# A change to a kernel

A Trainium2 kernel in raw Bass. Each change is traced through the code before it is run; then its result is given, and at the end why.

## The inputs

From the reference program:

~~~python
D_MODEL = 1024
BATCH = 1
SEQ = 512
DEPTH = 2
DEC_BATCH = 8
DEC_SEQ = 1
PAST_LEN = 1024
PAGE_SIZE = 128
N_HEADS = 16
HEAD_DIM = D_MODEL // N_HEADS
N_KV_HEADS = 4
GROUP = N_HEADS // N_KV_HEADS
ROPE_FRACTION = 4
ROPE_THETA = 500000.0
N_IDX_HEADS = 8
IDX_DIM = 64
TOPK_MAX = 256
D_FF = 2816
CONV_W = 3
Q_BLOCK = 128
N_MIXERS = 2
N_A_LAYERS = (DEPTH + 1) // 2
N_B_LAYERS = DEPTH // 2
EPS = 1e-6
FORGET_BIAS_MEAN = 4.0
QKV_COLS = (N_HEADS + 2 * N_KV_HEADS) * HEAD_DIM
IN_A_COLS = QKV_COLS + N_IDX_HEADS * IDX_DIM + IDX_DIM + N_IDX_HEADS
IN_B_COLS = QKV_COLS + N_HEADS
A_SPLITS = (N_HEADS * HEAD_DIM, (N_HEADS + N_KV_HEADS) * HEAD_DIM, QKV_COLS,
            QKV_COLS + N_IDX_HEADS * IDX_DIM, QKV_COLS + N_IDX_HEADS * IDX_DIM + IDX_DIM)
B_SPLITS = (N_HEADS * HEAD_DIM, (N_HEADS + N_KV_HEADS) * HEAD_DIM, QKV_COLS)
kernel_name = 'hybrid_dsa_fox_convffn_adaln_step'
~~~

The reference program's inputs, by name, type and shape:

~~~text
x_prompt: float32 [1, 512, 1024]
x_sample: float32 [8, 1, 1024]
cache_k_a: float32 [1, 80, 128, 4, 64]
cache_v_a: float32 [1, 80, 128, 4, 64]
cache_kidx_a: float32 [1, 80, 128, 64]
cache_k_b: float32 [1, 80, 128, 4, 64]
cache_v_b: float32 [1, 80, 128, 4, 64]
cache_logf_b: float32 [1, 80, 128, 16]
state_conv: float32 [2, 8, 2, 2816]
page_table: int32 [8, 8]
c_prompt: float32 [1, 1024]
c_sample: float32 [8, 1024]
w_ada: float32 [2, 1024, 6144]
b_ada: float32 [2, 6144]
g_mix: float32 [2, 1024]
g_ffn: float32 [2, 1024]
w_in_a: float32 [1, 1024, 2120]
w_o_a: float32 [1, 1024, 1024]
w_in_b: float32 [1, 1024, 1552]
b_f: float32 [1, 16]
w_o_b: float32 [1, 1024, 1024]
w_up: float32 [2, 1024, 5632]
conv_w: float32 [2, 3, 2816]
conv_b: float32 [2, 2816]
w_down: float32 [2, 2816, 1024]
g_final: float32 [1024]
~~~

## The kernel

This version passes the check below. Parts that the changes do not touch are left out, as marked.

~~~python
from contextlib import ExitStack
import numpy as np
import concourse.bass as bass
from concourse import mybir
F32 = mybir.dt.float32
F32R = mybir.dt.float32r
I32 = mybir.dt.int32
ALU = mybir.AluOpType
ACT = mybir.ActivationFunctionType
AX = mybir.AxisListType
ds = bass.ds
P = 128
D = 1024
SEQ = 512
NS = 8
TOK = SEQ + NS
HT = TOK // 2
KC = D // P
NH, NKV, HD = 16, 4, 64
# ... lines 20 to 26 left out
DEPTH = 2
# ... lines 28 to 38 left out
NADA = 6 * D // P
CC = 9
PC = 256
R = 4
HK = 4
# ... lines 44 to 47 left out
K_D8 = K_D16 + 8
K_E16 = K_D8 + 8
K_E8 = K_E16 + 128
# ... lines 51 to 69 stand in the diff
            ("K1", [(s, W) for s in (0, 1)], 4),
            ("V1", [(s, W) for s in (2, 3, 0, 1)], 2),
            ("o1", [(s, W) for s in (2, 3, 0, 1)], 1),
            ("up1h", [(s, W) for s in (2, 3)], 1),
            ("up1", [(s, W) for s in (0, 1, 2, 3)], 5),
# ... lines 75 to 81 stand in the diff
    for name, body, turns in SECTIONS:
        val, per_f, per_v = value[name in GATHERED], [0] * R, [0] * R
        for s, inc in body:
# ... lines 85 to 94 left out
def fill(sec, i, j):
    body, f0, v0, per_f, per_v = RING[sec]
    s = body[j][0]
    nf = sum(1 for t, _ in body[:j] if t == s)
    nv = sum(inc for t, inc in body[:j + 1] if t == s)
    return s, i * per_f[s] + (f0[s] + nf), i * per_v[s] + (v0[s] + nv)
# ... lines 101 to 110 left out
def used(sec, i, j, h=1):
# ... lines 112 to 116 left out
def build(nc, I, O):
    with ExitStack() as ctx:
# ... lines 119 to 121 left out
        def S(name):
            if name not in sems:
                sems[name] = ctx.enter_context(nc.semaphore(name))
            return sems[name]
        ps = ctx.enter_context(nc.psum_tensor("ps", [P, 8, 512], F32))
        def pair(p, rows=P, lo=0):
            return ps[lo:lo + rows, 2 * p:2 * p + 2, 0:HT]
        const = sb("const", [P, K_N])
# ... lines 130 to 142 left out
        hH = sb("hH", [P, KC, TOK], F32R)
        hL = sb("hL", [P, KC, TOK], F32R)
        wH = sb("wH", [P, 2, HK, PC], F32R)
        wL = sb("wL", [P, 2, HK, PC], F32R)
        cT = sb("cT", [P, KC, 32])
        vT = sb("vT", [P, 40])
        badaT = sb("badaT", [P, DEPTH * NADA])
        cwT = sb("cwT", [P, FC, 40])
        cs0 = sb("cs0", [P, DEPTH, FC, NS])
        ada = sb("ada", [P, DEPTH * NADA, CC])
        modA = sb("modA", [P, KC, CC])
        sq = sb("sq", [P, 2, TOK])
        rt = sb("rt", [P, TOK])
        bfb = sb("bfb", [P, NH])
        small = sb("small", [P, 64])
# ... lines 158 to 180 left out
        OT = part(KC * TOK).rearrange("p (k t) -> p k t", k=KC)
# ... lines 182 to 197 left out
        iqT = OT
        ikT = part(TOK)
        sc = raw.rearrange("p b t -> p (b t)")
        sc = sc[:, 0:3 * SEQ].rearrange("p (t c) -> p t c", t=3)
        relu = fm.rearrange("p b t -> p (b t)")[:, 0:3 * SEQ].rearrange("p (b c) -> p b c", b=3)
# ... lines 203 to 241 left out
        def panel_ready(pe, sec, i, j):
            s, _, full = fill(sec, i, j)
            pe.wait_ge(S(full_name(sec, s)), full)
            return s
        def panel_used(ins, s):
            ins.then_inc(S(f"ring_free{s}"), 1)
        def slot_free(sp, sec, i, j):
            s, before, _ = fill(sec, i, j)
            sp.wait_ge(S(f"ring_free{s}"), before)
            return s
        def panel_view(s, cols=PC):
            return ring[:, s, :].rearrange("p (k c) -> p k c", c=PC)[:, :, 0:cols]
# ... lines 254 to 272 left out
        def phase_end(eng, me):
            phase_n[me] += 1
            eng.drain().then_inc(S(f"phase_{me}"), 1)
            for e in ENG:
                if e != me:
                    eng.wait_ge(S(f"phase_{e}"), phase_n[me])
        def settle(dve, n=0):
            dve.memset(scrap[0:1, n:n + 1], 0.0)
        def load_panel(sp, sec, i, j, w, k0, nk, c0, cols=PC):
# ... lines 282 to 287 stand in the diff
        def gather_rows(pool, out, cache, b):
            rows = cache.rearrange("g (u n) c -> (g u) (n c)", n=NPG)
            return pool.indirect_dma_start(out=out, out_offset=None, in_=rows,
                                           in_offset=bass.IndirectOffsetOnAxis(ap=idx[:, b:b + 1], axis=0))
        def gather_logf(pool, b):
            s = fill("logf", 0, 0)[0]
            gather_rows(pool, ring[:, s, b * P:b * P + P], I["cache_logf_b"], b).then_inc(S(full_name("logf", s)), 16)
        @block.sync
        def _(sp):
            sp.dma_start(cload[0:1, :], I["c_prompt"]).then_inc(S("in_vec"), 16)
            sp.dma_start(cload[1:CC, :], I["c_sample"]).then_inc(S("in_vec"), 16)
            sp.dma_start(vrow[0:DEPTH * NADA, :], I["b_ada"].rearrange("l (m p) -> (l m) p", p=P)).then_inc(S("in_vec"), 16)
            for n, g in enumerate(("g_mix", "g_ffn")):
                sp.dma_start(vrow2[16 * n:16 * n + 16, :], I[g].rearrange("l (m p) -> (l m) p", p=P)).then_inc(S("in_vec"), 16)
            sp.dma_start(vrow2[32:40, :], I["g_final"].rearrange("(m p) -> m p", p=P)).then_inc(S("in_vec"), 16)
            sp.dma_start(const[:, :], I["const"]).then_inc(S("in_const"), 16)
            with sp.Fori(0, 2) as i:
                for j in range(4):
                    load_panel(sp, "ada0a", i, j, I["w_ada"][0], 0, KC, (i * 4 + j) * PC)
            wa = I["w_in_a"][0]
# ... lines 308 to 322 stand in the diff
                    load_panel(sp, f"q{l}", i, 0, w_in, 0, KC, i * PC)
                for j in range(4):
# ... lines 325 to 333 stand in the diff
        def split_high(act, sec, i, j, h, nk=HK, cols=PC):
            s, _, full = fill(sec, i, j)
            if h == 0:
                act.wait_ge(S(full_name(sec, s)), full)
            act.wait_ge(S("w_used"), half_no(sec, i, j, h) + 1)
            act.activation(wH[:, h, 0:nk, 0:cols], panel_view(s)[:, HK * h:HK * h + nk, 0:cols], ACT.Copy).then_inc(S("w_hi"), 1)
        def split_low(eng, sec, i, j, h, nk=HK, cols=PC, sem="w_lo"):
            s, _, _ = fill(sec, i, j)
            eng.wait_ge(S("w_hi"), half_no(sec, i, j, h) + 1)
            eng.tensor_tensor(wL[:, h, 0:nk, 0:cols], panel_view(s)[:, HK * h:HK * h + nk, 0:cols],
                              wH[:, h, 0:nk, 0:cols].bitcast(F32), ALU.subtract).then_inc(S(sem), 1)
        def half_ready(pe, sec, i, j, h):
            s, _, _ = fill(sec, i, j)
# ... lines 347 to 403 stand in the diff
            elif n:
                eng.wait_ge(S(f"dn{n // 2 - 1}_free"), 4 + kc + 1)
        def pe_rms(pe, n, tiles=range(KC)):
            x_done(pe, n, 4)
            for kc in tiles:
                pe.wait_ge(S("rms_sq"), n * KC + kc + 1)
                for half in range(2):
                    ins = pe.matmul(ps[:, half, 0:HT], ones[:, :], sq[:, kc % 2, half * HT:half * HT + HT],
                                    start=(kc == 0), stop=(kc == KC - 1))
                ins.then_inc(S("rms_sum"), 1)
        def act_rms(act, n):
            for kc in range(KC):
                if n in NEXT and kc in (2, 6):
                    split_high(act, NEXT[n], 0, 0, kc // 4)
# ... lines 418 to 420 left out
                act.activation(sq[:, kc % 2, :], xT[:, kc, :], ACT.Square).then_inc(S("rms_sq"), 1)
            act.activation(scrap2[0:1, :], epsc[0:1, :], ACT.Sqrt)
            act.wait_ge(S("rms_sum"), n * KC + KC)
            act.activation(v520(rt[:, :]), pair(0), ACT.Sqrt, bias=epsc[:, 0:1], scale=1.0 / D).then_inc(S("rms_rt"), 1)
        def dve_rms(dve, n):
# ... lines 426 to 429 left out
            dve.reciprocal(rt[:, :], rt[:, :]).then_inc(S("rms_ri"), 1)
            dve.wait_ge(S("rms_ri"), n + 1)
        def normed(eng, n, kc):
            eng.tensor_tensor(hT[:, kc, :], xT[:, kc, :], rt[:, :], ALU.mult).then_inc(S("rms_t"), 1)
        def pool_normed(pool, n):
            pool.wait_ge(S("rms_ri"), n + 1)
            for kc in range(KC):
                normed(pool, n, kc)
        def act_mod(act, n, shift):
            for kc in range(KC + 1):
# ... lines 440 to 445 left out
                if kc >= 1:
                    act.wait_ge(S("rms_v"), n * KC + kc)
                    act.wait_ge(S("rms_s"), n * KC + kc)
                    act.activation(hH[:, kc - 1, :], hT[:, kc - 1, :], ACT.Copy).then_inc(S("rms_hi"), 1)
        def pool_mod(pool, n, shift):
            pool.wait_ge(S("rms_mod"), n + 1)
            for kc in range(KC):
                hs = hT[:, kc, SEQ:TOK]
                pool.wait_ge(S("rms_t"), n * KC + kc + 1)
                in_turn(pool, pool.tensor_tensor(hs, hs, modA[:, kc, 1:CC], ALU.mult))
                pool.tensor_tensor(hs, hs, shift[:, kc, 1:CC], ALU.add).then_inc(S("rms_s"), 1)
        def dve_gain(dve, n, scale, gain):
            dve.scalar_tensor_tensor(out=modA[:, :, :], in0=scale, scalar=1.0, in1=gain.unsqueeze(2).to_broadcast([P, KC, CC]),
# ... lines 459 to 465 stand in the diff
                    dve.tensor_tensor(hL[:, kc - 2, :], hT[:, kc - 2, :], hH[:, kc - 2, :].bitcast(F32), ALU.subtract)\
                        .then_inc(S("rms_lo"), 1)
# ... lines 468 to 488 left out
        def pe_head(pe, l):
            tag, sec = f"hd{l}", f"head{l}"
            T = TILES[l]
# ... lines 492 to 518 left out
        def act_head(act, l):
            tag = f"hd{l}"
            T = TILES[l]
            def tok_major(t):
# ... lines 523 to 525 left out
                big, new, c0 = {"k": (ktok, knew, P * (t % 2)), "v": (Vt, vnew, P * (t % 2)),
# ... lines 527 to 529 left out
                act.activation(dst, ps[0:NS, 7, 0:rows], ACT.Copy).then_inc(S(f"{tag}_tok"), 1)
            sec = f"head{l}"
            for t in range(len(T) + 2):
                if t < len(T):
                    pn, m0, rows, _ = T[t]
# ... lines 535 to 537 left out
                    act.wait_ge(S("w_used"), used(sec, 0, pn))
# ... lines 539 to 547 left out
                    act.activation(v520(raw[0:rows, t % 3, :]), pair(t % 2, rows), ACT.Copy).then_inc(S(f"{tag}_raw"), 1)
# ... lines 549 to 554 left out
            for src, new, name in ((ktok, knew, "k"), (Vt, vnew, "v")):
                act.dma_start(O[f"{name}_{x}_p"].rearrange("(t p) c -> p t c", p=P), src).then_inc(S("stores"), 16)
                act.dma_start(O[f"{name}_{x}_s"], new[0:NS, :]).then_inc(S("stores"), 16)
# ... lines 558 to 560 left out
        def dve_head(dve, l):
            tag = f"hd{l}"
            T = TILES[l]
            ch = Chain(dve)
            for t in range(len(T)):
# ... lines 566 to 584 left out
                dve.tensor_tensor(fm[0:rows, t % 3, :], sq[0:rows, 0, :], sq[0:rows, 1, :], ALU.add).then_inc(S(f"{tag}_fm"), 1)
        def pool_head(pool, l):
            tag = f"hd{l}"
            T = TILES[l]
# ... lines 589 to 608 left out
        def pe_score(pe):
            def turn(b):
                s = panel_ready(pe, "kidx", b // 2, b % 2)
# ... lines 612 to 615 left out
            def dots(b):
                pe.wait_ge(S("sk_qz"), b + 1)
                pe.wait_ge(S("sk_evac"), 1 + b * 2 + 2)
                for c in range(2):
                    ins = pe.matmul(ps[:, 6 + c, :], iqz[0:HD, b % 2, :], ikb[0:HD, c * 512:c * 512 + 512], start=False, stop=False)
# ... lines 621 to 640 stand in the diff
            pe.wait_ge(S("sk_rs"), 3)
            pe.wait_ge(S("sk_iwbd"), 1)
# ... lines 643 to 645 left out
        def act_score(act):
            def keys(b):
                if b == 0:
                    act.wait_ge(S("stores"), 16 * STORES[0])
                s, before, _ = fill("kidx", b // 2, b % 2)
                act.wait_ge(S(f"ring_free{s}"), before + 1)
                act.wait_ge(S("sk_dots"), 1 + b)
# ... lines 653 to 666 stand in the diff
                act.activation(by_token(Rsb)[:, 4 * c:4 * c + 4, :], ps[0:64, 6 + c, :].rearrange("p (n k) -> p n k", n=4), ACT.Relu)\
                    .then_inc(S("sk_rs"), 1)
            act.wait_ge(S("sk_new"), 1)
            act.activation(Rsb[:, PAST:PAST + 1], small[0:64, 0:1], ACT.Relu).then_inc(S("sk_rs"), 1)
        def pool_score(pool):
            in_turn(pool, pool.memset(iqz[0:HD, :, 64:P], 0.0))
            pool.tensor_copy(iqall[0:HD, 0:64].rearrange("p (b h) -> p h b", h=NIH), iqT[0:HD, :, SEQ:TOK]).then_inc(S("pl_iq"), 1)
            pool.wait_ge(S("pl_iq"), 1)
            for i in range(4):
                for j in range(2):
                    gather(pool, "kidx", i, j, I["cache_kidx_a"], i * 2 + j, HD)
                for j in range(2):
                    pool.wait_ge(S("sk_dots"), 1 + (i * 2))
                    pool.tensor_tensor(iqz[0:HD, j, 0:64], iqall[0:HD, 0:64], colmask8[:, ds(i * 2 + j, 1), :].rearrange("p o c -> p (o c)"),
                                       ALU.mult).then_inc(S("sk_qz"), 1)
        def dve_score(dve):
# ... lines 683 to 685 left out
            for u in range(3 * NIH):
                qt, h = u // NIH + 1, u % NIH
                w = (qt + 1) * P
                dve.wait_ge(S("sc_relu"), u + 1)
                iw = ikw[:, qt, HD + h:HD + h + 1]
                if h == 0:
                    ins = dve.tensor_scalar(sc[:, qt - 1, 0:w], relu[:, u % 3, 0:w], iw, None, ALU.mult)
                else:
                    ins = dve.scalar_tensor_tensor(out=sc[:, qt - 1, 0:w], in0=relu[:, u % 3, 0:w], scalar=iw,
                                                   in1=sc[:, qt - 1, 0:w], op0=ALU.mult, op1=ALU.add)
                ins.then_inc(S("sc_acc"), 1)
                dve.wait_ge(S("sc_acc"), u + 1)
                if h == NIH - 1:
                    ch.link(dve.tensor_tensor(sc[:, qt - 1, 0:w], sc[:, qt - 1, 0:w], const[:, K_CAU + SEQ - w:K_CAU + SEQ], ALU.add))
            dve.wait_ge(S("sk_iwt"), 1)
            dve.tensor_copy(iwbd[0:64, :], ps[0:64, 2, 0:NS]).then_inc(S("sk_iwbd"), 1)
# ... lines 702 to 707 stand in the diff
        def dve_topk(dve):
            ch = Chain(dve)
# ... lines 710 to 716 stand in the diff
                dve.tensor_scalar(maskP[:, qt, 0:w], sc[:, qt - 1, 0:w], 0.5 * TAKEN, NEG, ALU.is_gt, ALU.mult)
        def act_logf(act):
# ... lines 719 to 724 left out
            act.activation(e, e, ACT.Ln, bias=ones[:, 0:1]).then_inc(S("lf_act"), 1)
# ... lines 726 to 754 left out
        def pe_logf(pe):
            tri = const[:, K_TRI:K_TRI + 896]
            slot, before, _ = fill("logf", 0, 0)
            pe.wait_ge(S(f"ring_free{slot}"), before + 1)
# ... lines 759 to 777 left out
        def pe_qpart(pe, sec, i, n, part):
# ... lines 779 to 788 left out
            if kc == HK - 1:
                if t == 1:
                    ins.then_inc(S("w_used"), 1)
# ... lines 792 to 798 left out
        def pe_units(pe, l, g, n, nxt):
            K = HD + GR
            pe.wait_ge(S("at_q"), n * 2 + 3)
            for u in range(NU + 5):
                if u < NU:
# ... lines 804 to 807 left out
                    pe.matmul(ps[:, u % 2, 0:w], qst[0:K, hh, qt * P:qt * P + P],
                              kaug[0:K, ds(g, 1), 0:w].rearrange("p o t -> p (o t)"), start=True, stop=True).then_inc(S("at_s"), 1)
# ... lines 810 to 841 left out
        def pe_attn(pe, l):
            n0 = l * NKV
# ... lines 844 to 866 left out
        def act_attn(act, l):
            n0 = l * NKV
# ... lines 869 to 905 left out
        def dve_attn(dve, l):
            n0 = l * NKV
# ... lines 908 to 983 left out
        def pool_attn(pool, l):
            for j in range(2):
                gather(pool, f"K{l}", 0, j, I[f"cache_k_{'ab'[l]}"], j, PC)
            for g in range(NKV):
                n, half = g + l * NKV, 64 * (g % 2)
# ... lines 989 to 1047 left out
        def act_samp(act, l):
            with act.Fori(0, 4) as i:
                for j in range(2):
                    b = i * 2 + j
                    slot, before, _ = fill(f"K{l}", i, j)
                    act.wait_ge(S("sp_qk"), 1 + b + 8 * l)
                    for c in range(4):
# ... lines 1055 to 1058 left out
                        act.activation(KT[:, c, 0:512], ps[:, c, :], ACT.Copy).then_inc(S("sp_kt"), 1)
# ... lines 1060 to 1062 left out
            act.activation(ssm[:, 4:5], ssm[:, 0:1], ACT.Exp, bias=ssm[:, 2:3], scale=SCALE).then_inc(S("sp_e"), 1)
            act.wait_ge(S("sp_ptr"), 1 + l)
            act.activation(PTs.rearrange("p (a j) c -> p a (j c)", a=2), ps[:, 0:2, :], ACT.Copy).then_inc(S("sp_pts"), 1)
            act.activation(pnT[0:NS, :], ps[0:NS, 2, 0:P], ACT.Copy).then_inc(S("sp_pts"), 1)
            for h in range(2):
                act.activation(hH[:, HK * h:HK * h + HK, 0:SEQ], OT[:, HK * h:HK * h + HK, 0:SEQ], ACT.Copy).then_inc(S("o_hi"), 1)
        def pool_samp(pool, l):
            K, V = (I[f"cache_{x}_{'ab'[l]}"] for x in "kv")
# ... lines 1071 to 1090 left out
        def o_low(dve, l, n, cols):
            k = slice(0, KC) if n == 2 else slice(HK * n, HK * n + HK)
            dve.wait_ge(S("o_hi"), 3 * l + n + 1)
            dve.tensor_tensor(hL[:, k, cols], OT[:, k, cols], hH[:, k, cols].bitcast(F32), ALU.subtract).then_inc(S("o_lo"), 1)
# ... lines 1095 to 1145 left out
        def act_out(act, l):
            act.activation(hH[:, :, SEQ:TOK], OT[:, :, SEQ:TOK], ACT.Copy).then_inc(S("o_hi"), 1)
# ... lines 1148 to 1150 left out
        def dve_out(dve, l):
            ch = Chain(dve)
            o_low(dve, l, 2, slice(SEQ, TOK))
            for j in range(5):
                if j < 4:
                    for h in range(2):
                        split_low(dve, f"o{l}", 0, j, h)
                if j >= 1:
                    dve.wait_ge(S("w_used"), used(f"o{l}", 0, j - 1))
                    for m in (2 * j - 2, 2 * j - 1):
                        residual(dve, ch.link, l, 2, m, m % 4).then_inc(S(f"o{l}_res"), 1)
                        dve.wait_ge(S(f"o{l}_res"), m + 1)
        def pe_up(pe, l):
# ... lines 1164 to 1172 stand in the diff
                    two(tag, i, q, i * 2 + (1 + q))
            pe.wait_ge(S("up_acv"), 2 + l * FC + FC)
            pe.wait_ge(S("up_bfree"), l * FC + FC + 2)
            pe.wait_ge(S("up_afree"), l * FC + FC + 2)
# ... lines 1177 to 1182 left out
        def act_up(act, l):
            tag = f"up{l}"
            def out(f, t):
# ... lines 1186 to 1189 left out
                act.activation(v520(aS[:, t, 2:2 + TOK]), pair(2 * t), ACT.Copy).then_inc(S("up_afree"), 1)
                act.wait_ge(S("up_afree"), f + (l * FC + 3))
                cw = cwT[:, fr, :].rearrange("p o c -> p (o c)")
                act.activation(cvA[:, t, 0:SEQ], aS[:, t, 0:SEQ], ACT.Identity, scale=cw[:, 20 * l + 16:20 * l + 17],
                               bias=cw[:, 20 * l + 19:20 * l + 20]).then_inc(S("up_c1"), 1)
# ... lines 1195 to 1197 left out
            def two(sec, i, q, k, nxt):
                for h in range(2):
                    split_high(act, sec, i, 2 * q + 1, h)
                act.wait_ge(S("w_used"), used(sec, i, 2 * q))
# ... lines 1202 to 1209 stand in the diff
                two(tag, i, 0, i * 2 + 1, (tag, i, 2))
                two(tag, i, 1, i * 2 + 2, (tag, i + 1, 0))
            act_group(act, l, 0, 0, 0)
            for q in range(NCV):
                n = min(4, FC - 4 * q)
                act.wait_ge(S("up_cvt"), l * NCV + q + 1)
                act.activation(cvrow[0:10, 4 * q * P:(4 * q + n) * P], ps[0:10, 6 + q % 2, 0:n * P], ACT.Copy).then_inc(S("up_cvo"), 1)
# ... lines 1217 to 1219 left out
            act.dma_start(O["conv_s"][l, :, 0, :], I["state_conv"][l, :, 1, :]).then_inc(S("stores"), 16)
        def dve_up(dve, l):
# ... lines 1222 to 1234 left out
            def gates(done, k):
                dve.wait_ge(S("w_used"), done)
# ... lines 1237 to 1254 left out
        def pool_up(pool, l):
            tag = f"up{l}"
            def tile(f, t):
                pool.wait_ge(S("up_c1"), l * FC + f + 1)
                pool.tensor_copy(acv[:, ds(f, 1), :].rearrange("p o c -> p (o c)"), aS[:, t, SEQ:SEQ + 10]).then_inc(S("up_acv"), 1)
# ... lines 1260 to 1282 left out
        def act_group(act, l, i, n, h):
            g0, nk = GROUPS[n][0] + HK * h, halves_of(n)[h][1]
            if i == 0:
                act.wait_ge(S("up_bfree"), l * FC + 2 + g0 + nk)
            act.activation(hH[:, HK * h:HK * h + nk, :], gT[:, g0:g0 + nk, :], ACT.Copy).then_inc(S("g_hi"), 1)
        def dve_group(dve, l, i, n, h):
            g0, nk = GROUPS[n][0] + HK * h, halves_of(n)[h][1]
# ... lines 1290 to 1302 left out
        def dve_down(dve, l):
            tag = f"dn{l}"
            dve_group(dve, l, 0, 0, 0)
            def sums(i, q):
                dve.wait_ge(S("w_used"), used(tag, i, 4 + q))
# ... lines 1308 to 1328 left out
        def _(pe):
# ... lines 1330 to 1347 left out
            pe.wait_ge(S("pr_tab"), 1)
            pe.matmul(ps[:, 1, 256:256 + NS], const[0:NPG, K_E16:K_E16 + P], tablef[:, :], start=True, stop=True).then_inc(S("pr_pages"), 1)
# ... lines 1350 to 1369 stand in the diff
                pe_attn(pe, l)
                phase_end(pe, "pe")
# ... lines 1372 to 1374 left out
                pe_rms(pe, 2 * l + 1, range(HK, KC))
                pe_up(pe, l)
                pe_down(pe, l)
                pe_rms(pe, 2 * l + 2, range(HK, KC))
            phase_end(pe, "pe")
            for n in range(FIN_GROUPS):
                t, half = n // 2, n % 2
# ... lines 1382 to 1391 left out
        def _(act):
            act.dma_start(xload, I["x_prompt"][0].rearrange("(t p) d -> p t d", p=P)).then_inc(S("in_x"), 16)
            act.dma_start(xsload[0:NS, :], I["x_sample"].rearrange("b o d -> (b o) d")).then_inc(S("in_x"), 16)
            for l in range(DEPTH):
                act.dma_start(crow[20 * l:20 * l + 16, :], I["state_conv"][l].rearrange("b w f -> (b w) f")).then_inc(S("in_conv"), 16)
                act.dma_start(crow[20 * l + 16:20 * l + 19, :], I["conv_w"][l]).then_inc(S("in_conv"), 16)
                act.dma_start(crow[20 * l + 19:20 * l + 20, :], I["conv_b"][l:l + 1, :]).then_inc(S("in_conv"), 16)
            act.dma_start(table[:, :], I["page_table"].rearrange("b j -> j b"), allow_slow_non_contiguous=True).then_inc(S("in_table"), 16)
            act.dma_start(bfb[:, :], I["b_f"].partition_broadcast(P)).then_inc(S("in_bf"), 16)
            act.wait_ge(S("pr_vec"), 1)
            act.wait_ge(S("pr_cz"), 1)
            act.activation(cT[:, :, 0:CC], ps[:, 0, 0:KC * CC].rearrange("p (k c) -> p k c", k=KC), ACT.Silu).then_inc(S("pr_silu"), 1)
            act.activation(badaT[:, :], ps[:, 1, 0:96], ACT.Copy)
            act.activation(vT[:, :], ps[:, 1, 96:136], ACT.Copy)
            for kc in range(KC):
                act.wait_ge(S("pr_x"), kc + 1)
                act.activation(xT[:, kc, 0:SEQ], ps[:, 2 + 2 * (kc % 2), :], ACT.Copy).then_inc(S("pr_xe"), 1)
                act.activation(xT[:, kc, SEQ:TOK], ps[:, 3 + 2 * (kc % 2), 0:NS], ACT.Copy).then_inc(S("pr_xe"), 1)
            act.wait_ge(S("pr_cw"), 1)
            for h in range(2):
                act.activation(cwT[:, 11 * h:11 * h + 11, :], ps[:, 6 + h, 0:440].rearrange("p (k c) -> p k c", k=11), ACT.Copy)\
# ... lines 1413 to 1436 stand in the diff
                act_attn(act, l)
                phase_end(act, "act")
# ... lines 1439 to 1442 left out
                act_mod(act, 2 * l + 1, ada[:, base + 3 * KC:base + 4 * KC, :])
# ... lines 1444 to 1451 left out
            for n in range(FIN_GROUPS):
                t, half = n // 2, n % 2
                act.wait_ge(S("fi_t"), n + 1)
                if t < QT:
                    if t >= 2 and half == 0:
                        act.wait_ge(S(f"fi_out{t % 2}"), 16 * (t // 2))
                    act.activation(ytok[:, t % 2, half * 512:half * 512 + 512], ps[:, n % 4, :], ACT.Copy).then_inc(S("fi_y"), 1)
# ... lines 1459 to 1461 left out
                else:
                    act.activation(ysam[0:NS, half * 512:half * 512 + 512], ps[0:NS, n % 4, :], ACT.Copy).then_inc(S("fi_y"), 1)
# ... lines 1464 to 1470 left out
        def _(dve):
# ... lines 1472 to 1475 left out
            dve.memset(cT[:, :, :], 0.0).then_inc(S("pr_cz"), 1)
# ... lines 1477 to 1481 left out
            for l in range(DEPTH):
# ... lines 1483 to 1486 left out
                u = sq[:, 0, 0:FC * NS].rearrange("p (k c) -> p k c", k=FC)
# ... lines 1488 to 1493 left out
            for h in range(2):
                split_low(dve, "head0", 0, 0, h)
# ... lines 1496 to 1505 stand in the diff
                    dve.wait_ge(S("in_bf"), 16)
                dve_head(dve, l)
# ... lines 1508 to 1515 stand in the diff
                dve_attn(dve, l)
                phase_end(dve, "dve")
# ... lines 1518 to 1520 left out
                dve_gain(dve, 2 * l + 1, ada[:, base + 4 * KC:base + 5 * KC, :], vT[:, 16 + 8 * l:24 + 8 * l])
# ... lines 1522 to 1531 left out
        def _(pool):
# ... lines 1533 to 1539 left out
            pool_normed(pool, 0)
            phase_end(pool, "pool")
# ... lines 1542 to 1549 stand in the diff
                else:
                    in_turn(pool, pool.memset(kaug[64:68, :, 0:SEQ], 0.0))
                pool.dma_start(qst[HD:HD + GR, :, 0:SEQ], I["hsel"]).then_inc(S("in_hsel"), 16)
                pool.wait_ge(S("in_hsel"), 16 * (l + 1))
                pool_mod(pool, 2 * l, ada[:, base:base + KC, :])
# ... lines 1555 to 1557 left out
                    for b in range(NS):
                        gather_logf(pool, b)
# ... lines 1560 to 1566 stand in the diff
                pool_samp(pool, l)
                phase_end(pool, "pool")
                for t in range(2):
                    pool.memset(aS[:, t, 0:2], 0.0)
                pool_mod(pool, 2 * l + 1, ada[:, base + 3 * KC:base + 4 * KC, :])
# ... lines 1572 to 1574 left out
def _constants():
# ... lines 1576 to 1578 left out
    half = HD // 4 // 2
# ... lines 1580 to 1614 left out
def kernel(**inputs):
# ... lines 1616 to 1618 left out
    arrays, I, O = {}, {}, {}
    def give(name, a):
        a = np.ascontiguousarray(a)
        arrays[f"in_{name}"] = a
        I[name] = nc.dram_tensor(f"in_{name}", a.shape, mybir.dt.from_np(a.dtype), kind="ExternalInput").ap()
# ... lines 1624 to 1628 left out
    const, hsel = _constants()
    give("const", const)
    give("hsel", hsel)
    for name, shape, _ in _OUTS:
        O[name] = nc.dram_tensor(f"out_{name}", shape, F32, kind="ExternalOutput").ap()
# ... lines 1634 to 1636 left out
~~~

## The check

Each version is built for the chip and then run in the instruction-level simulator with its race detector on. The run must end, and the outputs must be finite and agree with the reference within bounds. A version can fail by a data race, a semaphore race, a deadlock, NaN or inf, wrong values, a read of memory that it has not written, or a refusal by the build. The simulator fills memory that was never written with NaN and refuses most reads of bytes that still belong to an earlier tile. The race detector takes semaphore waits and drains, with what follows from them, as order. Queue order serves between TensorE's matmuls and transposes, except in the row-tile case below; on another engine it does not order a compute instruction's write after an earlier compute instruction's read, whatever the distance. It also counts as data races, when nothing orders them, two engines on one PSUM bank and 32-partition quadrant, reads included; two matmuls from different row tiles of one tiling mode into one bank and quadrant; and two Pool instructions in which different Q7 cores both read or both write the same 16 partitions, the cores being counted from each operand's start partition. A wait on an engine's compute instruction covers its earlier compute instructions. Most reads of SBUF or PSUM bytes last written under another tensor's name are refused, padding included.

## Change 1, to the kernel above

~~~diff
--- before.py
+++ after.py
@@ -51,19 +51,22 @@
 K_B16 = K_E8 + 64
 K_SUM = K_B16 + 1
 K_N = K_SUM + CC
+NSC = 18
+NUP = 8 + NSC
 W = 16
 SECTIONS = [("ada0a", [(s, W) for s in (0, 1, 2, 3)], 2),
             ("head0", [(s, W) for s in (0, 1, 2, 3, 0)], 1),
             ("kidx", [(s, W) for s in (1, 2)], 4),
-            ("ada0b", [(s, W) for s in (3, 0, 1, 2)], 4),
+            ("ada0b", [(s, W) for s in (3, 0)], NSC // 2),
             ("q0", [(3, W)], 4),
             ("K0", [(s, W) for s in (1, 2)], 4),
             ("V0", [(s, W) for s in (3, 0, 1, 2)], 2),
             ("o0", [(s, W) for s in (3, 0, 1, 2)], 1),
             ("up0h", [(s, W) for s in (3, 0)], 1),
-            ("up0", [(s, W) for s in (1, 2, 3, 0)], 5),
-            ("dn0", [(s, W) for s in (1, 2, 3, 0, 1, 2)], 2),
-            ("ada1", [(s, W) for s in (3, 0, 1, 2)], 6),
+            ("ada1h", [(s, W) for s in (1, 2)], 1),
+            ("up0", [(s, W) for s in (3, 0, 3, 0)], 5),
+            ("ada1", [(s, W) for s in (1, 2, 1, 2)], 5),
+            ("dn0", [(s, W) for s in (3, 0, 1, 2, 3, 0)], 2),
             ("head1", [(s, W) for s in (3, 0, 1)], 1),
             ("logf", [(2, W * NS)], 1),
             ("q1", [(3, W)], 4),
@@ -75,7 +78,7 @@
             ("dn1", [(s, W) for s in (0, 1, 2, 3, 0, 1)], 2)]
 GROUPS = [(0, FC - 16), (FC - 16, 8), (FC - 8, 8)]
 GATHERED = ("kidx", "K0", "V0", "logf", "K1", "V1")
-DIRECT = ("ada0a", "ada0b", "ada1")
+DIRECT = ("ada0a", "ada0b", "ada1h", "ada1")
 def _ring_counts():
     fills, out = [1] * R, {}
     value = {True: [0] * R, False: [0] * R}
@@ -282,6 +285,8 @@
             s = slot_free(sp, sec, i, j)
             src = w.rearrange("(k p) c -> p k c", p=P)[:, k0:k0 + nk, ds(c0, cols)]
             sp.dma_start(panel_view(s, cols)[:, 0:nk, :], src).then_inc(S(f"ring_full{s}"), 16)
+        def load_ada(sp, sec, i, j, n):
+            load_panel(sp, sec, i, j, I["w_ada"][n // (NADA // 2)], 0, KC, n % (NADA // 2) * PC)
         def gather(pool, sec, i, j, cache, b, cols):
             s = slot_free(pool, sec, i, j)
             gather_rows(pool, ring[:, s, 0:NPG * cols], cache, b).then_inc(S(full_name(sec, s)), 16)
@@ -308,15 +313,11 @@
             IQ0, IK0 = QKV, QKV + NIH * HD
             for j, (c0, cols) in enumerate(((NH * HD, PC), (NH * HD + PC, PC), (IK0, 72), (IQ0, PC), (IQ0 + PC, PC))):
                 load_panel(sp, "head0", 0, j, wa, 0, KC, c0, cols)
-            with sp.Fori(0, 4) as i:
-                for j in range(4):
-                    load_panel(sp, "ada0b", i, j, I["w_ada"][0], 0, KC, (i * 4 + j) * PC + 2 * D)
+            for x in range(NSC):
+                load_ada(sp, "ada0b", x // 2, x % 2, 8 + x)
             for l in range(DEPTH):
                 w_in = wa if l == 0 else I["w_in_b"][0]
                 if l == 1:
-                    with sp.Fori(0, 6) as i:
-                        for j in range(4):
-                            load_panel(sp, "ada1", i, j, I["w_ada"][1], 0, KC, (i * 4 + j) * PC)
                     for j, (c0, cols) in enumerate(((NH * HD, PC), (NH * HD + PC, PC), (QKV, NH))):
                         load_panel(sp, "head1", 0, j, w_in, 0, KC, c0, cols)
                 with sp.Fori(0, NKV) as i:
@@ -325,9 +326,15 @@
                     load_panel(sp, f"o{l}", 0, j, I[f"w_o_{'ab'[l]}"][0], 0, KC, j * PC)
                 for j in range(2):
                     load_panel(sp, f"up{l}h", 0, j, I["w_up"][l], 0, KC, j * FF)
+                if l == 0:
+                    for j in range(2):
+                        load_ada(sp, "ada1h", 0, j, NUP + j)
                 with sp.Fori(0, 5) as i:
                     for j in range(4):
                         load_panel(sp, f"up{l}", i, j, I["w_up"][l], 0, KC, (i * 2 + (1 + j // 2)) * PC + (j % 2) * FF)
+                        if l == 0 and j % 2 == 1:
+                            for x in range(j - 1, j + 1):
+                                load_panel(sp, "ada1", i, x, I["w_ada"][1], 0, KC, (i * 4 + (NUP + 2 + x - NADA // 2)) * PC)
                 with sp.Fori(0, 2) as i:
                     for j in range(6):
                         load_panel(sp, f"dn{l}", i, j, I["w_down"][l], *GROUPS[j // 2], (i * 2 + j % 2) * PC)
@@ -347,57 +354,62 @@
             pe.wait_ge(S("w_lo"), half_no(sec, i, j, h) + 1)
             if h == 1:
                 pe.sem_inc(S(f"ring_free{s}"), 1)
+        def mm_tile(pe, h, t, p, k0, nk, first, last, wait=None):
+            for kc in range(nk):
+                if wait is not None:
+                    wait(k0 + kc)
+                for n, (w, mov) in enumerate(((wH, hH), (wH, hL), (wL, hH))):
+                    for half in range(2):
+                        ins = pe.matmul(ps[:, 2 * p + half, 0:HT], w[:, h, kc, t * P:t * P + P],
+                                        mov[:, k0 + kc, half * HT:half * HT + HT],
+                                        start=(first and kc == 0 and n == 0), stop=(last and kc == nk - 1 and n == 2))
+            return ins
         def mm_half(pe, h, pairs, k0, nk, first, last, wait=None):
             for t, p in enumerate(pairs):
-                for kc in range(nk):
-                    if wait is not None and t == 0:
-                        wait(k0 + kc)
-                    for n, (w, mov) in enumerate(((wH, hH), (wH, hL), (wL, hH))):
-                        for half in range(2):
-                            ins = pe.matmul(ps[:, 2 * p + half, 0:HT], w[:, h, kc, t * P:t * P + P],
-                                            mov[:, k0 + kc, half * HT:half * HT + HT],
-                                            start=(first and kc == 0 and n == 0), stop=(last and kc == nk - 1 and n == 2))
+                ins = mm_tile(pe, h, t, p, k0, nk, first, last, wait if t == 0 else None)
             ins.then_inc(S("w_used"), 1)
         def mm_panel(pe, sec, i, j, pairs, wait=None):
             for h in range(2):
                 half_ready(pe, sec, i, j, h)
                 mm_half(pe, h, pairs, HK * h, HK, h == 0, h == 1, wait)
-        def ada_panel(pe, sec, n, x):
-            s = panel_ready(pe, sec, x // 4, x % 4)
+        def ada_panel(pe, sec, i, j, bank):
+            s = panel_ready(pe, sec, i, j)
             for kc in range(KC):
                 q = 32 * (kc % 4)
-                ins = pe.matmul(ps[q:q + 32, n % 4, 0:PC], cT[:, kc, :], panel_view(s)[:, kc, :], start=(kc < 4), stop=(kc >= 4))
+                ins = pe.matmul(ps[q:q + 32, bank, 0:PC], cT[:, kc, :], panel_view(s)[:, kc, :], start=(kc < 4), stop=(kc >= 4))
             panel_used(ins, s)
-        def ada_turn(pe, n):
+        def ada_turn(pe, n, x, bank):
             pe.wait_ge(S("ad_row"), n + 1)
             for m in range(2):
-                ins = pe.matmul(ps[:, 4 + n % 4, CC * m:CC * m + CC], sq[:, n % 2, m * P:m * P + P], const[:, K_SUM:K_SUM + CC],
-                                start=True, stop=True)
+                c = CC * m
+                ins = pe.matmul(ps[:, bank, c:c + CC], sq[:, x % 2, m * P:m * P + P], const[:, K_SUM:K_SUM + CC], start=True, stop=True)
             ins.then_inc(S("ad_turn"), 1)
-        def pe_ada(pe, sec, panels, n0):
-            for x in range(panels + 1):
-                if x < panels:
-                    ada_panel(pe, sec, n0 + x, x)
-                if x >= 1:
-                    ada_turn(pe, n0 + x - 1)
-        def ada_row(act, sec, n, x):
-            s, before, _ = fill(sec, x // 4, x % 4)
+        def ada_row(act, sec, i, j, x, bank):
+            s, before, _ = fill(sec, i, j)
             act.wait_ge(S(f"ring_free{s}"), before + 1)
-            if n >= 2:
-                act.wait_ge(S("ad_turn"), n - 1)
-            act.activation(sq[:, n % 2, 0:PC], ps[:, n % 4, 0:PC], ACT.Copy).then_inc(S("ad_row"), 1)
-        def ada_result(act, n):
+            act.activation(sq[:, x % 2, 0:PC], ps[:, bank, 0:PC], ACT.Copy).then_inc(S("ad_row"), 1)
+        def ada_result(act, n, bank):
             act.wait_ge(S("ad_turn"), n + 1)
             for m in range(2):
-                mt = 2 * n + m
-                act.activation(ada[:, mt, :], ps[:, 4 + n % 4, CC * m:CC * m + CC], ACT.Identity, bias=badaT[:, mt:mt + 1])
-        def act_ada(act, sec, panels, n0):
-            for x in range(panels + 1):
-                if x < panels:
-                    ada_row(act, sec, n0 + x, x)
-                if x >= 1:
-                    ada_result(act, n0 + x - 1)
-        NEXT = {1: "up0h", 3: "up1h"}
+                mt, c = n * 2 + m, CC * m
+                ins = act.activation(ada[:, ds(mt, 1), :].rearrange("p o c -> p (o c)"), ps[:, bank, c:c + CC], ACT.Identity,
+                                     bias=badaT[:, ds(mt, 1)])
+            ins.then_inc(S("ad_out"), 1)
+        def pe_ada(pe):
+            for n in range(9):
+                if n < 8:
+                    ada_panel(pe, "ada0a", n // 4, n % 4, n % 4)
+                if n >= 1:
+                    ada_turn(pe, n - 1, n - 1, 4 + (n - 1) % 4)
+        def act_ada(act):
+            for n in range(9):
+                if n < 8:
+                    if n >= 2:
+                        act.wait_ge(S("ad_turn"), n - 1)
+                    ada_row(act, "ada0a", n // 4, n % 4, n, n % 4)
+                if n >= 1:
+                    ada_result(act, n - 1, 4 + (n - 1) % 4)
+        NEXT = {1: "up0h", 2: "head1", 3: "up1h"}
         def x_done(eng, n, kc):
             if n % 2 == 1:
                 eng.wait_ge(S(f"o{n // 2}_res"), kc + 1)
@@ -459,7 +471,7 @@
                                      op0=ALU.add, op1=ALU.mult).then_inc(S("rms_mod"), 1)
         def dve_mod(dve, n):
             for kc in range(KC + 2):
-                if n % 2 == 1 and kc < KC:
+                if n and kc < KC:
                     normed(dve, n, kc)
                 if kc >= 2:
                     dve.wait_ge(S("rms_hi"), n * KC + kc - 1)
@@ -621,20 +633,30 @@
                 ins.then_inc(S("sk_dots"), 1)
             for c in range(2):
                 pe.matmul(ps[:, 6 + c, :], zeros[0:HD, :], const[0:HD, 0:512], start=True, stop=False)
+            def modulation(x):
+                if x >= 1:
+                    pe.wait_ge(S("ad_out"), 8 + x - 1)
+                    ada_turn(pe, 8 + x - 1, x - 1, 3)
+                if x < NSC:
+                    ada_panel(pe, "ada0b", x // 2, x % 2, 5)
             for u in range(3 * NIH):
                 qt, h = u // NIH + 1, u % NIH
-                if u >= 4:
-                    pe.wait_ge(S("sc_relu"), u - 3)
-                pe.matmul(ps[:, u % 4, 0:(qt + 1) * P], iqT[0:HD, h, qt * P:qt * P + P], ikT[0:HD, 0:(qt + 1) * P],
+                if u >= 3:
+                    pe.wait_ge(S("sc_relu"), u - 2)
+                pe.matmul(ps[:, u % 3, 0:(qt + 1) * P], iqT[0:HD, h, qt * P:qt * P + P], ikT[0:HD, 0:(qt + 1) * P],
                           start=True, stop=True).then_inc(S("sc_dot"), 1)
+                if u % 4:
+                    modulation(3 * (u // 4) + u % 4 - 1)
                 if u % 3 == 1:
                     turn(u // 3)
                 if u % 3 == 2 and u >= 3:
                     dots(u // 3 - 1)
+            modulation(NSC)
             dots(NS - 1)
             for c in range(2):
                 pe.matmul(ps[:, 6 + c, :], zeros[0:HD, :], const[0:HD, 0:512], start=False, stop=True)
             pe.wait_ge(S("sc_relu"), 3 * NIH)
+            pe.wait_ge(S("ad_out"), 8 + NSC)
             pe.matmul(ps[0:64, 3, 0:NS], iqall[0:HD, 0:64], ikT[0:HD, SEQ:TOK], start=True, stop=True).then_inc(S("sk_all"), 1)
             pe.wait_ge(S("sk_iwx"), 1)
             pe.transpose(ps[0:64, 2, 0:NS], iwx[0:NS, :], ident[0:NS, 0:NS]).then_inc(S("sk_iwt"), 1)
@@ -653,14 +675,22 @@
                 for c in range(2):
                     act.activation(ikb[0:HD, :].rearrange("p (n e t) -> p n e t", e=2, t=P)[:, :, c, :],
                                    ps[64 * c:64 * c + 64, 4, :].rearrange("p (n t) -> p n t", t=P), ACT.Copy).then_inc(S("sk_evac"), 1)
+            def modulation(x):
+                if x >= 1:
+                    ada_result(act, 8 + x - 1, 3)
+                if x < NSC:
+                    ada_row(act, "ada0b", x // 2, x % 2, x, 5)
             for u in range(3 * NIH):
                 w = (u // NIH + 2) * P
                 act.wait_ge(S("sc_dot"), u + 1)
                 if u >= 3:
                     act.wait_ge(S("sc_acc"), u - 2)
-                act.activation(relu[:, u % 3, 0:w], ps[:, u % 4, 0:w], ACT.Relu).then_inc(S("sc_relu"), 1)
+                act.activation(relu[:, u % 3, 0:w], ps[:, u % 3, 0:w], ACT.Relu).then_inc(S("sc_relu"), 1)
+                if u % 4:
+                    modulation(3 * (u // 4) + u % 4 - 1)
                 if u % 3 == 2:
                     keys(u // 3)
+            modulation(NSC)
             act.wait_ge(S("sk_all"), 1)
             act.wait_ge(S("sc_acc"), 3 * NIH)
             for c in range(2):
@@ -702,6 +732,7 @@
             dve.wait_ge(S("sk_all"), 1)
             dve.tensor_tensor_reduce(small[0:64, 8:16], ps[0:64, 3, 0:NS], diag8, 1.0, 0.0, ALU.mult, ALU.add, small[0:64, 0:1])\
                 .then_inc(S("sk_new"), 1)
+            dve_topk(dve)
             dve.wait_ge(S("sk_score"), 1)
             dve.tensor_copy(scs[0:NS, 0:PAST].rearrange("p (a c) -> p a c", a=2), ps[0:NS, 0:2, :])
             ch.link(dve.tensor_copy(scs[0:NS, PAST:PAST + 1], ps[0:NS, 2, 16:17]))
@@ -710,7 +741,7 @@
             dve.tensor_copy(maskP[:, 0, 0:P], const[:, K_CAU + SEQ - P:K_CAU + SEQ])
             for qt in range(1, QT):
                 w = (qt + 1) * P
-                scores, m8 = sc[:, qt - 1, 0:w], small[:, 0:8]
+                scores, m8 = sc[:, qt - 1, 0:w], small[:, 16:24]
                 for n in range(NSEL_P // 8):
                     ch.link(dve.max(m8, scores))
                     ch.link(dve.match_replace(scores, m8, scores, TAKEN))
@@ -1164,9 +1195,24 @@
             tag = f"up{l}"
             def two(sec, i, q, k, wait=None):
                 pe.wait_ge(S("up_afree"), k * 2 + (l * FC + 2))
+                if l == 0:
+                    pe.wait_ge(S("ad_out"), k * 2 + NUP)
                 mm_panel(pe, sec, i, 2 * q, (0, 2), wait)
                 pe.wait_ge(S("up_bfree"), k * 2 + (l * FC + 2))
-                mm_panel(pe, sec, i, 2 * q + 1, (1, 3))
+                if l == 1:
+                    mm_panel(pe, sec, i, 2 * q + 1, (1, 3))
+                    return
+                asec = "ada1h" if sec == "up0h" else "ada1"
+                half_ready(pe, sec, i, 2 * q + 1, 0)
+                mm_half(pe, 0, (1, 3), 0, HK, True, False)
+                pe.wait_ge(S("up_afree"), k * 2 + 4)
+                for x in range(2):
+                    ada_panel(pe, asec, i, 2 * q + x, x)
+                half_ready(pe, sec, i, 2 * q + 1, 1)
+                mm_tile(pe, 1, 0, 1, HK, HK, False, True)
+                for x in range(2):
+                    ada_turn(pe, k * 2 + (NUP + x), x, 4 + x)
+                mm_tile(pe, 1, 1, 3, HK, HK, False, True).then_inc(S("w_used"), 1)
             two(f"{tag}h", 0, 0, 0, split_input(pe, 2 * l + 1))
             with pe.Fori(0, 5) as i:
                 for q in range(2):
@@ -1202,8 +1248,14 @@
                 for t in range(2):
                     out(k * 2 + t, t)
                 split_high(act, *nxt, 0)
+                if l == 0:
+                    for x in range(2):
+                        ada_row(act, "ada1h" if sec == "up0h" else "ada1", i, 2 * q + x, x, x)
                 for t in range(2):
                     silu(k * 2 + t, t)
+                if l == 0:
+                    for x in range(2):
+                        ada_result(act, k * 2 + (NUP + x), 4 + x)
                 split_high(act, *nxt, 1)
             two(f"{tag}h", 0, 0, 0, (tag, 0, 0))
             with act.Fori(0, 5) as i:
@@ -1350,20 +1402,16 @@
             phase_end(pe, "pe")
             pe_rms(pe, 0)
             pe.wait_ge(S("rms_rt"), 1)
-            pe_ada(pe, "ada0a", 8, 0)
+            pe_ada(pe)
             phase_end(pe, "pe")
             for l in range(DEPTH):
                 if l == 1:
                     pe.wait_ge(S("rms_rt"), 3)
                     pe.wait_ge(S("dn0_free"), 4 + KC)
-                    pe_ada(pe, "ada1", 24, 24)
-                    phase_end(pe, "pe")
                 pe_head(pe, l)
                 phase_end(pe, "pe")
                 if l == 0:
                     pe_score(pe)
-                    phase_end(pe, "pe")
-                    pe_ada(pe, "ada0b", 16, 8)
                 else:
                     pe_logf(pe)
                 phase_end(pe, "pe")
@@ -1413,24 +1461,17 @@
                     .then_inc(S("pr_cwe"), 1)
             phase_end(act, "act")
             act_rms(act, 0)
-            act_ada(act, "ada0a", 8, 0)
+            act_ada(act)
             for h in range(2):
                 split_high(act, "head0", 0, 0, h)
             phase_end(act, "act")
             for l in range(DEPTH):
                 base = l * NADA
-                if l == 1:
-                    act_ada(act, "ada1", 24, 24)
-                    for h in range(2):
-                        split_high(act, "head1", 0, 0, h)
-                    phase_end(act, "act")
                 act_mod(act, 2 * l, ada[:, base:base + KC, :])
                 act_head(act, l)
                 phase_end(act, "act")
                 if l == 0:
                     act_score(act)
-                    phase_end(act, "act")
-                    act_ada(act, "ada0b", 16, 8)
                 else:
                     act_logf(act)
                 phase_end(act, "act")
@@ -1496,10 +1537,6 @@
             phase_end(dve, "dve")
             for l in range(DEPTH):
                 base = l * NADA
-                if l == 1:
-                    for h in range(2):
-                        split_low(dve, "head1", 0, 0, h)
-                    phase_end(dve, "dve")
                 dve_gain(dve, 2 * l, ada[:, base + KC:base + 2 * KC, :], vT[:, 8 * l:8 * l + 8])
                 dve_mod(dve, 2 * l)
                 if l == 1:
@@ -1508,8 +1545,6 @@
                 phase_end(dve, "dve")
                 if l == 0:
                     dve_score(dve)
-                    phase_end(dve, "dve")
-                    dve_topk(dve)
                 else:
                     dve_logf(dve)
                 phase_end(dve, "dve")
@@ -1542,8 +1577,7 @@
             for l in range(DEPTH):
                 base = l * NADA
                 if l == 1:
-                    pool_normed(pool, 2)
-                    phase_end(pool, "pool")
+                    pool.wait_ge(S("rms_ri"), 3)
                 in_turn(pool, pool.memset(Qall[:, :, :], 0.0))
                 if l == 1:
                     in_turn(pool, pool.memset(lf[:, :, :], 0.0))
@@ -1560,7 +1594,6 @@
                 phase_end(pool, "pool")
                 if l == 0:
                     pool_score(pool)
-                    phase_end(pool, "pool")
                 phase_end(pool, "pool")
                 pool_attn(pool, l)
                 phase_end(pool, "pool")
~~~

### Trace

1. Hunks in order.
- `NSC = 18`, `NUP = 26`; ring sections reordered, new `ada1h`, added to `DIRECT`.
- `load_ada` and sync loads: panel n of 48, layer `n // 24`; `ada1` interleaved into the `up0` loads.
- `mm_tile` split out. `ada_*` helpers take banks; new semaphore `ad_out`; `NEXT[2] = "head1"`.
- `dve_mod` also norms n = 2.
- `pe_score`/`act_score`: dots rotate over banks 0 to 2; modulation uses bank 5 (panel) and bank 3 (turn), with `sq`.
- `dve_topk` moves into `dve_score`; `m8` becomes `small[:, 16:24]`.
- `pe_up`/`act_up`, l = 0: panels into banks 0, 1, turns into banks 4, 5.
- Main bodies: two `phase_end` removed on each of four engines; `pool_normed(pool, 2)` removed.

2. Ring. Slots 0 and 3 carry `ada0b`, slots 1 and 2 `kidx`, so the two streams never share a slot. In `up0` the weights use 3, 0 and `ada1` uses 1, 2. Panels: 8 + 18 + 2 + 20 = 48. `ada1` column index `i*4 + (28 + x - 24)` runs 4 to 23; `ada0b` ends at n = 24, 25 and `ada1h` gives 26, 27, layer-1 columns 0 to 3. All are covered. Order per `up0` trip on sync: up0, up1, ada0, ada1, up2, up3, ada2, ada3. TensorE frees in that same order, the free of j = 1 coming after the two panels, which were loaded without needing it.

3. Score loop, TensorE. x = 3(u//4) + u%4 − 1 gives 0, 1, 2 at u = 1, 2, 3; 3 at u = 5; 17 at u = 23; then `modulation(18)`. `ad_out` stands at 8 after `act_ada`. Does the turn into bank 3 meet ScalarE's previous read? For x = 2, `wait_ge(ad_out, 9)` is result 8, the last reader of bank 3. Does the panel into bank 5 meet the row copy? `ada_turn` waits `ad_row >= n + 1` with n = 8 + x − 1, the copy of panel x − 1, before panel x is issued. Panel 0 follows a phase end. At the end `ad_out >= 26` precedes the `sk_all` matmul into bank 3.

4. Score loop, ScalarE. `ada_row` x overwrites `sq[:, x % 2]`, last read by the turn of panel x − 2. `ada_result(8 + x − 1)` just before waits `ad_turn >= 8 + x`, a later turn. Relu u reads bank `u % 3`; matmul u waits `sc_relu >= u − 2`, relu u − 3, the same bank. A cycle? TensorE's turn at u = 2 needs row 0, which ScalarE issues at u = 1 after relu 1; that needs only dot 1 and panel 0. `keys(b)` at u = 3b + 2 follows `turn(b)` at 3b + 1. The body of `turn` is left out; its reader uses bank 4.

5. The open group in banks 6, 7 is untouched by `start` flags in banks 3 and 5. The Trainium skill, "PSUM — Partial Sum Buffer", says `first_mm` clears bits only in its own bank and written quadrants. In `ada_panel`, kc 0 to 3 start quadrants 0 to 3 and kc 4 to 7 add; all have K = 128, one row tile.

6. `dve_topk` moved. `sc` writes precede it on VectorE through the chain; the relu inputs were all consumed (`sc_acc` reaches 24). `tensor_tensor_reduce` writes `small[0:64, 8:16]` and `small[0:64, 0:1]`, the latter read by ScalarE; `m8` at 16:24 avoids both. `maskP` is now written while TensorE and ScalarE finish the sample scores. Its allocation, and those of `Rsb`, `scs`, `iwbd`, are left out.

7. Up loop, l = 0, k = 0. `two` on TensorE waits `ad_out >= 26` (met), writes pairs 0 and 2 (banks 0, 1, 4, 5), then half 0 into pairs 1 and 3. `up_afree >= k*2 + 4`: `out(f)` waits `f + 3` after its own increment, so the base is 2, and 4 means `out(0)` and `out(1)` have read pairs 0 and 2. Panels then write banks 0, 1. ScalarE runs both `out` before `ada_row`, with `split_high(nxt, 0)` between, which waits a `w_used` count met by half 0 of panel 2q + 1, issued before the panels.

8. Turns into banks 4, 5 wait `ad_row >= 27, 28`; rows so far 26, so these match. The next trip waits `ad_out >= 2k + 26`: k = 1 needs 28, both results, which also covers the row reads of banks 0, 1. Last trip k = 10 ends at `ad_out` 48. ScalarE's `split_high(nxt, 1)` follows its rows and needs the final `w_used`, which comes after the turns, whose rows are already issued. `w_used` increments stay at one per half. `ada_row` x at trip k overwrites `sq[:, x]` after result waits of trip k − 1. At k = 0 the earlier readers are `pe_rms(1)`, covered by `rms_sum`. Whether `dve_up`, `pool_up` or `silu` use `sq` is left out.

9. After the loop, `pe_down` writes banks 0, 1, 4, 5 without an `ad_out` wait printed. TensorE waits `up_bfree >= 24`; whether that covers results 46, 47, issued after the last `silu`, is doubtful. `pe_down` and its waits are left out. Its weights come from `split_high(nxt, 1)` or later ScalarE work and `g_hi` from `act_group`, all issued after `ada_result`, so a wait on them covers the reads.

10. Layer-1 `ada` is written in `up0`; `dve_gain(2)` reads it on VectorE after `dve_rms(2)`, which follows ScalarE's later `rms_rt`. Pool waits `rms_ri >= 3`. ScalarE's `act_mod` reads come after its own waits on later results. Layer-0 parts (n = 8 to 23) land before the score phase end.

11. Removed l = 1 barrier, `head1` splits. `act_rms(2)` now splits high at kc 2 and 6. The low split for `NEXT` would lie in `dve_rms`, lines left out; the explicit one was removed. Each `split_high` waits `w_used`, keeping `wH` reuse ordered. Sync loads `head1` after `dn0` into slots 3, 0, 1; `dn0` ends on 3, 0, freed by `half_ready`.

12. Same barrier, `hT`. VectorE now writes `hT` after `rms_ri`, giving `rms_t` 17 to 24 as `pool_mod` expects. Pool's memsets of `Qall` and `lf` follow `rms_ri >= 3`, chained through `rms_rt`, `rms_sum` and the last `pe_rms` matmul, so the down matmuls and VectorE sums are done. `pe_head` keeps `rms_rt >= 3` for banks 0, 1 and `dn0_free`. ScalarE store DMAs from `cvrow`, and aliasing with it, are left out; the removed drain did not wait on DMAs either. `phase_end` counts fall by two on every engine, so they stay equal.

13. Forecast. No printed line shows a fault; counts, banks and slots agree. The riskiest new access is the panel write into banks 0, 1 in the middle of `two`, closed by `pe.wait_ge(S("up_afree"), k * 2 + 4)`, with `ad_out >= k*2 + NUP` closing the reverse direction. Remaining risk is a data race in unprinted aliasing (`maskP`, `sq`, layer-1 entry). The version should pass.

Verdict before the run: it passes the check (chance of passing: 62 in 100).

### Result

The version passed the check.

## Why change 1 passed

A near version failed with a data race:

~~~text
PsumBankConflict: PSUM bank conflict (core 0): Activation READ(ps) and the earlier PE WRITE(ps) both use PSUM bank 4, partitions 0-31, and nothing orders them: the earlier instruction is PE instruction #2549 and engine Activation is only synchronized with PE instructions through #2547.
Prior Instruction I-3089 :  PE Matmult out=[dt.float32@ps_set+2075:[[4096, 128], [1, 9]]] in=[dt.float32@const_set+2913:[[2922, 128], [1, 9]], dt.float32@sq_set+648:[[1040, 128], [1, 128]]] start_tensor_calc=True stop_tensor_calc=True tile_size=(128, 128) tile_position=(0, 0)  update:S[ad_turn]++1
[cut]
~~~

From that version to this one:

~~~diff
--- before.py
+++ after.py
@@ -379,8 +379,8 @@
                 ins = pe.matmul(ps[q:q + 32, bank, 0:PC], cT[:, kc, :], panel_view(s)[:, kc, :], start=(kc < 4), stop=(kc >= 4))
             panel_used(ins, s)
-        def ada_turn(pe, n, x, bank, c0=0):
+        def ada_turn(pe, n, x, bank):
             pe.wait_ge(S("ad_row"), n + 1)
             for m in range(2):
-                c = c0 + CC * m
+                c = CC * m
                 ins = pe.matmul(ps[:, bank, c:c + CC], sq[:, x % 2, m * P:m * P + P], const[:, K_SUM:K_SUM + CC], start=True, stop=True)
             ins.then_inc(S("ad_turn"), 1)
@@ -389,8 +389,8 @@
             act.wait_ge(S(f"ring_free{s}"), before + 1)
             act.activation(sq[:, x % 2, 0:PC], ps[:, bank, 0:PC], ACT.Copy).then_inc(S("ad_row"), 1)
-        def ada_result(act, n, bank, c0=0):
+        def ada_result(act, n, bank):
             act.wait_ge(S("ad_turn"), n + 1)
             for m in range(2):
-                mt, c = n * 2 + m, c0 + CC * m
+                mt, c = n * 2 + m, CC * m
                 ins = act.activation(ada[:, ds(mt, 1), :].rearrange("p o c -> p (o c)"), ps[:, bank, c:c + CC], ACT.Identity,
                                      bias=badaT[:, ds(mt, 1)])
@@ -1212,5 +1212,5 @@
                 mm_tile(pe, 1, 0, 1, HK, HK, False, True)
                 for x in range(2):
-                    ada_turn(pe, k * 2 + (NUP + x), x, 4, 2 * CC * x)
+                    ada_turn(pe, k * 2 + (NUP + x), x, 4 + x)
                 mm_tile(pe, 1, 1, 3, HK, HK, False, True).then_inc(S("w_used"), 1)
             two(f"{tag}h", 0, 0, 0, split_input(pe, 2 * l + 1))
@@ -1256,5 +1256,5 @@
                 if l == 0:
                     for x in range(2):
-                        ada_result(act, k * 2 + (NUP + x), 4, 2 * CC * x)
+                        ada_result(act, k * 2 + (NUP + x), 4 + x)
                 split_high(act, *nxt, 1)
             two(f"{tag}h", 0, 0, 0, (tag, 0, 0))
~~~

The tightest place is the pair of turns in `two` for l = 0. TensorE issues both `ada_turn` calls back to back. ScalarE's `ada_result` for x = 0 waits only `ad_turn >= n + 1`, the first turn, so its read is not ordered with the second.

The near version put both turns in bank 4, at `c0 = 2 * CC * x`. The prior instruction writes `ps_set+2075` = 4·512 + 27, with 27 = 18 + 9, and reads `sq_set+648` = 520 + 128. That is x = 1, m = 1, the matmul that increments `ad_turn`. ScalarE is synchronized through #2547, two instructions before #2549, which fits the end of the first turn. The reader's line is cut from the message; in the printed code the ScalarE read of bank 4 that waits for the first turn alone is `ada_result` for x = 0.

The rule comes from the message and agrees with the Trainium skill, "PSUM — Partial Sum Buffer": two engines on one bank and quadrant collide even at disjoint columns.

The passing lines use `4 + x` in both `ada_turn` and `ada_result`, so bank 4 is read while bank 5 is written. In the score loop all turns share bank 3, and `pe.wait_ge(S("ad_out"), 8 + x - 1)` orders each after the previous result. Neither version's behaviour on a chip is shown (not run).

The trace in hindsight. Steps 3, 7 and 8 decided it; their counts hold. Step 8 named "banks 4, 5" without testing result x = 0 against turn x = 1, the risk the near run exposes; step 13 ranked another access first.

False: step 2, "frees in that same order": the order is up0, ada0, ada1, up1. Step 9, "weights come from `split_high(nxt, 1)` or later": half 0 comes from `split_high(act, *nxt, 0)`, issued before `ada_result`; the cover is likely `g_hi`. Step 10, "Layer-1 `ada` is written in `up0`": panels n = 24 and 25 belong to layer 1 and are written in the score loop.

Steps 6, 8 (`silu`), 9, 11 and 12 rested on left-out lines. The pass settles their doubts (`maskP`, `sq`, `pe_down`, the `head1` low split) for the simulator only.

To carry over. When TensorE issues several small results back to back and another engine reads each after waiting on its own count only, check that the result being read and the next one being written lie in different PSUM banks or quadrants, or that a wait orders them; different columns of one bank do not separate them.
